# A change to a kernel

A Trainium2 kernel in Tile. Each change is traced through the code before it is run; then its result is given, and at the end why.

## The inputs

From the reference program:

~~~python
D_MODEL = 1024
BATCH = 1
SEQ = 256
DEPTH = 2
CHUNK = 64
Q_BLOCK = 128
N_GROUPS = 4
GROUP_WIDTH = D_MODEL // N_GROUPS
D_MIX = N_GROUPS * GROUP_WIDTH
HEAD_DIM = 64
N_HEADS_G = GROUP_WIDTH // HEAD_DIM
DIFF_D = HEAD_DIM // 2
Q_LORA = 256
KV_LORA = 128
QK_NOPE = 64
QK_ROPE = 32
V_HEAD = HEAD_DIM
ROPE_THETA = 10000.0
IDX_HEADS = 8
IDX_DIM = 32
TOPK_MAX = 256
BAND_CHUNKS = 8
REL_CLIP = 128
D_FF = 2816
N_EXPERTS = 8
TOP_K = 2
D_FF_EXPERT = 3584
N_DENSE = (DEPTH + 1) // 2
N_MOE = DEPTH // 2
EPS = 1e-6
IN_LAYOUT = (
    ('a_q', N_HEADS_G * 2 * DIFF_D), ('a_k', N_HEADS_G * 2 * DIFF_D), ('a_v', N_HEADS_G * 2 * DIFF_D),
    ('b_qd', Q_LORA), ('b_kvd', KV_LORA), ('b_kr', QK_ROPE),
    ('c_q', GROUP_WIDTH), ('c_k', GROUP_WIDTH), ('c_v', GROUP_WIDTH),
    ('c_qi', IDX_HEADS * IDX_DIM), ('c_ki', IDX_DIM), ('c_wi', IDX_HEADS),
    ('d_q', GROUP_WIDTH), ('d_k', GROUP_WIDTH), ('d_v', GROUP_WIDTH),
)
DEPTH_2 = 1
N_HEADS_NA = 8
GRID_W = 64
def setup_inputs(seed=0):
    out = dict(first_inputs(seed))
    for name, value in second_inputs(seed + 1).items():
        if name != "x":
            out[name + "_2"] = value
    return out
def setup_inputs(seed=0):
    import zlib
    import numpy as np
    out = dict(_drawn_inputs(seed))
    spreads = {}
    factors = {'mla_q_norm_g': 8.0, 'band_rel_bias': 2.978, 'ffn2_post_g_2': 3.524}
    for name, (base, spread) in spreads.items():
        noise = np.random.default_rng([zlib.crc32(name.encode()), seed]).standard_normal(out[name].shape)
        drawn = base * np.exp(spread * noise) if base else spread * noise
        out[name] = jnp.asarray(drawn.astype(out[name].dtype))
    for name, factor in factors.items():
        out[name] = (out[name] * factor).astype(out[name].dtype)
    return out
~~~

## The kernel

This version passes the check below. Parts that the changes do not touch are left out, as marked.

~~~python
import math
from contextlib import ExitStack
import concourse.bass as bass
import concourse.tile as tile
from concourse import mybir
from concourse._compat import with_exitstack
F32 = mybir.dt.float32
F32R = mybir.dt.float32r
BF16 = mybir.dt.bfloat16
I32 = mybir.dt.int32
AF = mybir.ActivationFunctionType
ALU = mybir.AluOpType
AX = mybir.AxisListType
D = 1024
T = 128
NEG = -1e30
EPS = 1e-6
D_IN = 3016
D_FF = 2816
FFE = 3584
NE = 8
ADA = 6 * D
W_IN_BLOCKS = ((1696, 2208), (2208, 2504), (1184, 1696), (768, 1184), (0, 512), (512, 768), (2504, 3016))
FF_BLOCKS = ((0, 256),) + tuple((a, a + 512) for a in range(256, D_FF, 512))
FFE_BLOCKS = tuple((a, a + 512) for a in range(0, FFE, 512))
QKV_BLOCKS = tuple((i * 512, i * 512 + 512) for i in range(6))
HALVES = ((0, 512), (512, 1024))
CST_ATT = 4 * 128 + 4 * 256 + 128 + 256
CST_LC = 512
STAGES = 4
MOE_EXTRA = 4
FFN_EXTRA = 4
CST_GEN = 128 * 5 + 128
def up_granules(blocks):
    return [(kg * 4, 4, c0, c1) for c0, c1 in blocks for kg in range(2)]
def down_granules(blocks):
    return [(c0 // 128, (c1 - c0) // 128, n0, n1) for c0, c1 in blocks for n0, n1 in HALVES]
def out_granules():
    return [(kg * 4, 4, n0, n1) for kg in range(2) for n0, n1 in HALVES]
PLANS = {
# ... lines 41 to 49 left out
OFFS = {}
# ... lines 51 to 56 left out
COLS = {}
# ... lines 58 to 63 left out
NCOLS = _n
ROW_GM0, ROW_GF0, ROW_GM1, ROW_GF1, ROW_FIN, ROW_P1, ROW_PM, ROW_P2, ROW_OG = range(9)
@with_exitstack
def kernel_body(ctx: ExitStack, tc: tile.TileContext, a: dict, out: bass.AP):
    nc = tc.nc
    PS = bass.MemoryType.PSUM
    per = ctx.enter_context(tc.tile_pool(name="per", bufs=1))
    stp = ctx.enter_context(tc.tile_pool(name="stp", bufs=STAGES))
    spl = ctx.enter_context(tc.tile_pool(name="spl", bufs=4))
    wk = ctx.enter_context(tc.tile_pool(name="wk", bufs=2))
    psum = ctx.enter_context(tc.tile_pool(name="psum", bufs=4, space=PS))
    def hps(name="hps"):
        return psum.tile([T, 512], F32, tag="h", name=name, bufs=2)
    def pps(name="pps"):
        return psum.tile([T, 512], F32, tag="pj", name=name, bufs=2)
    def aps(name="aps"):
        return psum.tile([T, 512], F32, tag="acc", name=name)
    def small(shape, dt=F32, name="sm", bufs=2):
        return wk.tile(shape, dt, tag=f"{name}{shape[1]}", name=name, bufs=bufs)
    cols = per.tile([T, NCOLS], F32, name="cols")
    nc.scalar.dma_start(cols, a["cols"])
    gen = per.tile([T, CST_GEN], F32, name="gen")
    nc.scalar.dma_start(gen, a["cst_gen"])
    x = [per.tile([T, D], F32, name=f"x{t}") for t in range(2)]
# ... lines 88 to 95 left out
    def col(name):
        s, e = COLS[name]
        return cols[:, s:e]
    extra = {"pool": None, "n": 0, "free": 0}
    def wload(key, flat, i, base=0, pool=None, tag="st"):
        k0, nk, c0, c1 = PLANS[key][i]
        w = c1 - c0
        o = base + OFFS[key][0][i]
        if pool is None:
            pool = stp
            if extra["pool"] is not None:
                extra["n"] += 1
                if extra["n"] > STAGES and extra["n"] % 2:
                    pool, tag = extra["pool"], "sx"
        st = pool.tile([T, 2048], F32, tag=tag, name=tag)
        nc.sync.dma_start(st[:, :nk * w], flat[o:o + T * nk * w].rearrange("(p f) -> p f", p=T))
        return st, nk, w
    def stages(pool):
        extra["pool"] = pool
        extra["n"] = 0
    def wsplit(ld, pool=None, pre=""):
        st, nk, w = ld
        res = []
        for k in range(0, nk, 2):
            n = min(2, nk - k)
            hi = (pool or spl).tile([T, 1024], F32R, tag=pre + "hi", name="hi")
            lo = (pool or spl).tile([T, 1024], F32R, tag=pre + "lo", name="lo")
            src = st[:, k * w:(k + n) * w]
            nc.scalar.copy(hi[:, :n * w], src)
            nc.vector.tensor_tensor(lo[:, :n * w], src, hi[:, :n * w].bitcast(F32), op=ALU.subtract)
            for j in range(n):
                res.append((hi[:, j * w:(j + 1) * w], lo[:, j * w:(j + 1) * w]))
        return res
    def mm3(ps, xh, xl, wh, wl, start, stop):
        nc.tensor.matmul(ps, xh, wh, start=start, stop=False)
        nc.tensor.matmul(ps, xh, wl, start=False, stop=False)
        nc.tensor.matmul(ps, xl, wh, start=False, stop=stop)
    def split_to(hi, lo, src):
        nc.scalar.copy(hi, src)
        nc.vector.tensor_tensor(lo, src, hi.bitcast(F32), op=ALU.subtract)
    def rsqrt(v, y, u, z, r, scale):
        nc.vector.tensor_scalar(y.bitcast(I32), v.bitcast(I32), -0.5, float(0x5F3759DF), op0=ALU.mult, op1=ALU.add)
        def residue():
            if v.shape[-1] == 1:
                nc.vector.scalar_tensor_tensor(u, y, y, v, op0=ALU.mult, op1=ALU.mult)
            else:
                nc.vector.tensor_tensor(u, y, y, op=ALU.mult)
                nc.vector.tensor_tensor(u, u, v, op=ALU.mult)
# ... lines 144 to 150 left out
    def sum_tile(k):
        return small([T, 8], name=f"rs{k}")
    def rstd(s, parts, n, scale=1.0):
        v, y, u, z, r = (s[:, i:i + 1] for i in range(2, 7))
        if parts == 2:
            nc.vector.scalar_tensor_tensor(v, s[:, 0:1], n * EPS, s[:, 1:2], op0=ALU.add, op1=ALU.add)
        else:
            nc.vector.tensor_scalar(v, s[:, 0:1], n * EPS, None, op0=ALU.add)
        rsqrt(v, y, u, z, r, scale * math.sqrt(n))
        return r
    def rms(parts, n, k, scale=1.0):
        s = sum_tile(k)
        for i, p in enumerate(parts):
            j = wk.tile([T, p.shape[-1]], BF16, tag="junk", name="junk", bufs=2, padded_shape=[T, 512])
            nc.scalar.activation(j, p, AF.Square, accum_out=s[:, i:i + 1])
        return rstd(s, len(parts), n, scale)
    def halves(v):
        return [v[:, 0:512], v[:, 512:1024]]
    def norm_y(t):
        r = rms(halves(x[t]), D, f"x{t}")
        y = wk.tile([T, D], F32, tag="y", name="y", bufs=2)
        for h in range(2):
            nc.vector.tensor_scalar(halves(y)[h], halves(x[t])[h], r, None, op0=ALU.mult)
        return y
    def hT_tiles():
        return [(wk.tile([T, 8, T], F32R, tag="hT", name="hTh", bufs=4),
                 wk.tile([T, 8, T], F32R, tag="hT", name="hTl", bufs=4)) for _ in range(2)]
    def norm_tr(t, y):
        ps = []
        for c in range(0, 8, 4):
            p = hps("trn")
            for j in range(4):
                nc.tensor.transpose(p[:, j * T:(j + 1) * T], y[:, (c + j) * T:(c + j + 1) * T], ident)
            ps.append(p)
        return ps
    def norm_ev(t, y, ps, hT, gain, shift=None):
        for c, p in zip((0, 4), ps):
            full = y[:, c * T:(c + 4) * T].rearrange("p (a b) -> p a b", a=4)
# ... lines 189 to 200 left out
            split_to(hT[t][0][:, c:c + 4, :], hT[t][1][:, c:c + 4, :], full)
    def scaled_hT(t, hT, gain):
        for h in range(2):
            p = hps("trx")
            for j in range(4):
                nc.tensor.transpose(p[:, j * T:(j + 1) * T], halves(x[t])[h][:, j * T:(j + 1) * T], ident)
            for j in range(4):
                c, src = 4 * h + j, p[:, j * T:(j + 1) * T]
                g = gain[:, c:c + 1]
                nc.scalar.activation(hT[t][0][:, c, :], src, AF.Copy, scale=g)
                nc.vector.scalar_tensor_tensor(hT[t][1][:, c, :], src, g, hT[t][0][:, c, :].bitcast(F32),
                                               op0=ALU.mult, op1=ALU.subtract)
    def row_rstd(t, k):
        return rms(halves(x[t]), D, f"{k}{t}")
    def norm_hT(t, hT, gain, shift=None):
        y = norm_y(t)
        norm_ev(t, y, norm_tr(t, y), hT, gain, shift)
    s_col = per.tile([T, 8], F32, name="s_col")
    nc.scalar.activation(s_col, col("c"), AF.Silu)
    s_rep = wk.tile([T, 8, T], F32, tag="hT", name="s_rep", bufs=4)
    nc.vector.tensor_copy(s_rep, s_col.unsqueeze(2).to_broadcast([T, 8, T]))
    mods = {}
    def ada(l, sec, on_pe=()):
        base = l * OFFS["ada"][1]
        if on_pe:
            acc = wk.tile([T, D], F32, tag="hT", name="adacc", bufs=4)
        else:
            acc = wk.tile([T, D], F32, tag="y", name="adacc", bufs=2)
        p = [aps(f"adp{h}") for h in range(2)] if on_pe else None
        first = True
# ... lines 231 to 252 left out
        m = per.tile([T, 8], F32, name=f"mod{l}_{sec}")
        mods[l, sec] = m
        if on_pe:
            for h in range(2):
                nc.tensor.matmul(p[h], ones, halves(acc)[h], start=False, stop=True)
            for h in range(2):
                jk = wk.tile([T, 512], BF16, tag="junk", name="adj", bufs=2)
# ... lines 260 to 275 left out
    def load_row(r):
        row = wk.tile([T, D], F32, tag="row", name="row", bufs=2)
        nc.scalar.dma_start(row, a["rows"][r:r + 1, :].to_broadcast([T, D]))
        return row
    def project(hT, key, flat, bi, base=0):
        p = [pps(f"pj{t}") for t in range(2)]
        for kg in range(2):
            ld = wload(key, flat, 2 * bi + kg, base=base)
            w = ld[2]
            ws = wsplit(ld)
            for t in range(2):
                for k in range(4):
                    kk = kg * 4 + k
                    mm3(p[t][:, :w], hT[t][0][:, kk, :], hT[t][1][:, kk, :], *ws[k], kk == 0, kk == 7)
        return [q[:, :w] for q in p]
# ... lines 291 to 293 left out
        def step(kg, t):
            if kg not in ws:
                ws[kg] = [wsplit(wload("w_out", flat, kg * 2 + n, base=base)) for n in range(2)]
            if acc[t] is None:
                acc[t] = [aps(f"o{t}{n}") for n in range(2)]
            for n in range(2):
                for k in range(4):
                    kk = kg * 4 + k
                    mm3(acc[t][n], oT[t][0][:, kk, :], oT[t][1][:, kk, :], *ws[kg][n][k], kk == 0, kk == 7)
            if kg == 1:
                post(t, acc[t])
        return step
    def gated_residual(row):
        def post(t, acc):
            for n in range(2):
                xs = halves(x[t])[n]
                nc.vector.tensor_tensor(acc[n], acc[n], halves(row)[n], op=ALU.mult)
                nc.vector.tensor_tensor(xs, acc[n], xs, op=ALU.add)
        return post
    def normed_residual(row, scale=1.0):
        def post(t, acc):
            r = rms(acc, D, f"p{t}", scale)
            for n in range(2):
                xs = halves(x[t])[n]
                nc.vector.scalar_tensor_tensor(acc[n], acc[n], r, halves(row)[n], op0=ALU.mult, op1=ALU.mult)
                nc.vector.tensor_tensor(xs, acc[n], xs, op=ALU.add)
        return post
    def dense_ffn(hT, w1, w3, w2, post, hook=None, r=None):
        with ExitStack() as es:
            fp = es.enter_context(tc.tile_pool(name="ffp", bufs=2, reuse_waits="tile"))
            stages(es.enter_context(tc.tile_pool(name="ffx", bufs=FFN_EXTRA, reuse_waits="tile")))
# ... lines 325 to 327 left out
            def transposes(b, g, t):
                nw = (FF_BLOCKS[b][1] - FF_BLOCKS[b][0]) // T
                p = hps("gtr")
                for j in range(nw):
                    nc.tensor.transpose(p[:, j * T:(j + 1) * T], g[t][:, j * T:(j + 1) * T], ident)
                gh = fp.tile([T, 512], F32R, tag=f"gh{t}", name="gh")
                gl = fp.tile([T, 512], F32R, tag=f"gl{t}", name="gl")
                split_to(gh[:, :nw * T], gl[:, :nw * T], p[:, :nw * T])
                return gh, gl
            prev = None
            for b in range(nb + 1):
                gT = [None, None]
                if b < nb:
                    w = FF_BLOCKS[b][1] - FF_BLOCKS[b][0]
                    hs = []
                    for wi, flat in enumerate((w1, w3)):
# ... lines 344 to 353 left out
                        if wi == 0:
                            for t in range(2):
                                s = fp.tile([T, 512], F32, tag="s", name="s", bufs=3)
                                nc.scalar.activation(s[:, :w], p[t][:, :w], AF.Silu, scale=r[t] if r else 1.0)
                                hs.append(s)
                        else:
                            g = []
                            for t in range(2):
                                gg = fp.tile([T, 512], F32, tag="g", name="g", bufs=4)
                                if r:
                                    nc.vector.scalar_tensor_tensor(gg[:, :w], p[t][:, :w], r[t], hs[t][:, :w],
                                                                   op0=ALU.mult, op1=ALU.mult)
                                else:
                                    nc.vector.tensor_tensor(gg[:, :w], hs[t][:, :w], p[t][:, :w], op=ALU.mult)
                                g.append(gg)
                else:
                    gT = [transposes(b - 1, prev, t) for t in range(2)]
                if prev is not None:
                    last = b == nb
                    ws = []
                    if last:
                        ws = [wsplit(wload("f2", w2, 2 * (b - 1) + n)) for n in range(2)]
                        order = [(t, n) for t in range(2) for n in range(2)]
                    else:
                        order = [(t, n) for n in range(2) for t in range(2)]
                    for t, n in order:
                        if n == len(ws):
                            ws.append(wsplit(wload("f2", w2, 2 * (b - 1) + n)))
                        for k in range(len(ws[n])):
                            mm3(acc[t][n], gT[t][0][:, k * T:(k + 1) * T], gT[t][1][:, k * T:(k + 1) * T],
                                *ws[n][k], b == 1 and k == 0, last and k == len(ws[n]) - 1)
                        if last and n == 1:
                            post(t, acc[t])
                if b < nb:
                    prev = g
                if hook is not None:
                    hook(b)
    def softmax(t, nk, hs, logits, bias, lg):
        nh = len(hs)
        nm = small([T, nh], name="nm", bufs=3)
        sm = small([T, nh], name="sme", bufs=3)
        rc = small([T, nh], name="rc", bufs=3)
        for i, h in enumerate(hs):
            nc.vector.tensor_tensor_reduce(lg[:, i, :nk], logits(h), bias(h), op0=ALU.add, op1=ALU.min,
                                           scale=-1.0, scalar=3e38, accum_out=nm[:, i:i + 1])
            nc.scalar.activation(lg[:, i, :nk], lg[:, i, :nk], AF.Exp, bias=nm[:, i:i + 1], scale=-1.0,
                                 accum_out=sm[:, i:i + 1])
        nc.vector.reciprocal(rc, sm)
        return rc, sm
    ev = [0]
    def evac(dst, src, act=2):
        ev[0] += 1
        if ev[0] % act:
            nc.scalar.copy(dst, src)
        else:
            nc.vector.tensor_copy(dst, src)
    def transpose_p(ap, pt, lg, idx, nk):
        nkc = nk // T
        per_bank = 4 // nkc
        for i0 in range(0, len(idx), per_bank):
            sub = idx[i0:i0 + per_bank]
            p = hps("ptr")
            for j, i in enumerate(sub):
                for kc in range(nkc):
                    s = (j * nkc + kc) * T
                    nc.tensor.transpose(p[:, s:s + T], lg[:, i, kc * T:(kc + 1) * T], ident)
            evac(pt[:, i0:i0 + len(sub), :nkc, :],
                 p[:, :len(sub) * nk].rearrange("p (a b c) -> p a b c", a=len(sub), b=nkc))
    def pv(po, pt, heads, v, nk):
        nkc = nk // T
        for i, h in enumerate(heads):
            for kc in range(nkc):
                nc.tensor.matmul(po[:, i, :], pt[:, i, kc, :], v(h, kc), start=kc == 0, stop=kc == nkc - 1)
    def per_head(v, n):
        return v.unsqueeze(2).to_broadcast([T, v.shape[-1], n])
    def put_oT(oT, t, ch, o, gcol=None):
        n = o.shape[-1] // T
        p = hps("otr")
        for c in range(n):
            nc.tensor.transpose(p[:, c * T:(c + 1) * T], o[:, c * T:(c + 1) * T], ident)
        src = p[:, :n * T].rearrange("p (c q) -> p c q", c=n)
        if gcol is not None:
            f = o.rearrange("p (c q) -> p c q", c=n)
            nc.scalar.activation(f, src, AF.Copy, scale=gcol)
            src = f
        split_to(oT[t][0][:, ch:ch + n, :], oT[t][1][:, ch:ch + n, :], src)
    def mix1(l, hT, hook, post):
        base = l * OFFS["w_in"][1]
        with tc.tile_pool(name="ap", bufs=1, reuse_waits="tile") as ap:
            att = ap.tile([T, CST_ATT], F32, tag="att", name="att")
            nc.scalar.dma_start(att, a["cst_att"])
            oT = [(ap.tile([T, 8, T], F32R, name=f"oTh{t}"), ap.tile([T, 8, T], F32R, name=f"oTl{t}"))
                  for t in range(2)]
            NK = (128, 256)
            def alibi(t, h):
                return att[:, h * 128:(h + 1) * 128] if t == 0 else att[:, 512 + h * 256:512 + (h + 1) * 256]
            def mask(t):
                return att[:, 1536:1664] if t == 0 else att[:, 1664:1920]
            def dba(t, h):
                return dbias[:, h * 128:(h + 1) * 128] if t == 0 else dbias[:, 512 + h * 256:512 + (h + 1) * 256]
            def nat(bi, w, tag="nat", pad=512):
                p = project(hT, "w_in", a["w_in"], bi, base=base)
                r = []
                for t in range(2):
                    n = ap.tile([T, w], F32, tag=tag, name=f"nat{bi}{t}", bufs=4 if tag == "nat" else 2,
                                padded_shape=[T, pad])
                    nc.scalar.copy(n, p[t])
                    r.append(n)
                hook(bi)
                return r
            def qT_from(srcs, scale, name):
                q = ap.tile([T, 2, 256], F32, tag="qT", name=name, bufs=2)
                for t in range(2):
                    p = hps("qtr")
                    for c in range(2):
                        nc.tensor.transpose(p[:, c * T:(c + 1) * T], srcs[t][:, c * T:(c + 1) * T], ident)
                    nc.scalar.activation(q[:, :, t * T:(t + 1) * T],
                                         p[:, :256].rearrange("p (c q) -> p c q", c=2), AF.Copy, scale=scale)
                return q
            def kbd_from(srcs, name):
                kb = ap.tile([T, 2, 2, 256], F32, tag="kbd", name=name, bufs=4)
                nc.gpsimd.memset(kb, 0.0)
                for t in range(2):
                    p = hps("ktr")
                    for c in range(2):
                        nc.tensor.transpose(p[:, c * T:(c + 1) * T], srcs[t][:, c * T:(c + 1) * T], ident)
                    pc = p[:, :256].rearrange("p (c q) -> p c q", c=2)
                    for g in range(2):
                        evac(kb[g * 64:(g + 1) * 64, :, g, t * T:(t + 1) * T], pc[g * 64:(g + 1) * 64])
                return kb
            def kbd4_from(srcs, name):
                kb = ap.tile([T, 4, 256], F32, tag="kbd", name=name, bufs=4)
                nc.gpsimd.memset(kb, 0.0)
                p = hps("ktr4")
                for t in range(2):
                    nc.tensor.transpose(p[:, t * T:(t + 1) * T], srcs[t], ident)
                for g in range(4):
                    evac(kb[g * 32:(g + 1) * 32, g, :], p[g * 32:(g + 1) * 32, :256])
                return kb
            def pair_logits(t, qT, kb):
                nk = NK[t]
                cache = {}
                def f(h):
                    hp, i = divmod(h, 2)
                    if hp not in cache:
                        p = aps("lgp")
                        nc.tensor.matmul(p[:, :2 * nk].rearrange("p (a b) -> p a b", a=2),
                                         qT[:, hp, t * T:(t + 1) * T], kb[:, hp, :, :nk], start=True, stop=True)
                        cache[hp] = p
                    return cache[hp][:, i * nk:(i + 1) * nk]
                return f
            def lgt(n=4):
                return ap.tile([T, n, 256], F32, tag="lg", name="lg", bufs=2)
            def ptt():
                return ap.tile([T, 2, 2, T], F32, tag="pT", name="pT", bufs=3)
            def onat():
                return ap.tile([T, 256], F32, tag="k1", name="onat", bufs=4)
            def finish(t, ch, lg, rc, v):
                nk = NK[t]
                po = aps("po")[:, :256].rearrange("p (h e) -> p h e", h=4)
                for i in (0, 2):
                    pt = ptt()
                    transpose_p(ap, pt, lg, [i, i + 1], nk)
                    pv(po[:, i:i + 2, :], pt, [i, i + 1], v, nk)
                o = onat()
                nc.vector.tensor_tensor(o.rearrange("p (h e) -> p h e", h=4), po, per_head(rc, 64), op=ALU.mult)
                put_oT(oT, t, ch, o)
            pend = [None]
            def unit(S, P):
                S()
                if pend[0] is not None:
                    pend[0]()
                pend[0] = P
            def flush():
                pend[0]()
                pend[0] = None
            def head_unit(t, ch, logits, bias, v, pre=None):
                nk = NK[t]
                st = {}
                def S():
                    lg = lgt()
                    if pre is not None:
                        pre(lg)
                    st["lg"] = lg
                    st["rc"], _ = softmax(t, nk, range(4), logits(), bias(lg), lg)
                def P():
                    finish(t, ch, st["lg"], st["rc"], v)
                return S, P
            a1 = nat(4, 512)
            a2 = nat(5, 256, "natv", 256)
            lamv = ap.tile([T, 160], F32, tag="k1", name="lamv", bufs=4, padded_shape=[T, 256])
# ... lines 545 to 562 left out
            def a_unit(t, c):
# ... lines 564 to 566 left out
                def S():
                    cache = {}
                    def alog(i):
                        k = i // per_b
                        if k not in cache:
                            p = aps("alg")
                            nc.tensor.matmul(p.rearrange("p (a b) -> p a b", a=per_b), qTa[:, c, t * T:(t + 1) * T],
                                             kba[c][:, k * per_b:(k + 1) * per_b, :nk], start=True, stop=True)
                            cache[k] = p
                        i = i % per_b
                        return cache[k][:, i * nk:(i + 1) * nk]
                    lg = lgt()
                    st["lg"] = lg
                    st["rc"], st["sm"] = softmax(t, nk, range(4), alog, lambda i: alibi(t, c * 2 + i // 2), lg)
                def P():
                    lg, rc = st["lg"], st["rc"]
# ... lines 583 to 595 left out
                    pv(po[:, 2 * c:2 * c + 2, :], pt, range(2),
                       lambda i, kc: a2[kc][:, (c * 2 + i) * 64:(c * 2 + i + 1) * 64], nk)
                    if c == 0:
                        return
# ... lines 600 to 604 left out
                    for h in range(4):
                        j = wk.tile([T, 64], BF16, tag="junk", name="junk", bufs=2, padded_shape=[T, 512])
# ... lines 607 to 620 left out
            for t in range(2):
                krep = ap.tile([T, 4, 32], F32, tag="k1", name="krep", bufs=4, padded_shape=[T, 8, 32])
# ... lines 623 to 626 left out
            for t in range(2):
# ... lines 628 to 630 left out
                sc = ap.tile([T, 256], F32, tag="k1", name="sc", bufs=4)
                first = True
                for c in range(2):
                    nh = 512 // nk
                    for g0 in range(0, 4, nh):
# ... lines 636 to 638 left out
                        rl = ap.tile([T, 512], F32, tag="rl", name="rl", bufs=2)
                        nc.scalar.activation(rl, p, AF.Relu)
                        for g in range(nh):
                            h = c * 4 + g0 + g
                            nc.vector.scalar_tensor_tensor(sc[:, :nk], rl[:, g * nk:(g + 1) * nk], wi[:, h:h + 1],
                                                           mask(t) if first else sc[:, :nk],
                                                           op0=ALU.mult, op1=ALU.add)
                            first = False
                for _ in range(8):
                    m8 = small([T, 8], name="m8")
# ... lines 649 to 653 left out
            ust = stp.tile([T, 2048], F32, tag="st", name="ust")
# ... lines 655 to 658 left out
            qTb = ap.tile([96, 4, 256], F32, tag="kbd", name="qTb", bufs=4)
            kTb = ap.tile([96, 4, 256], F32, tag="kbd", name="kTb", bufs=4)
            vb = []
            def bc(v, n):
                return v.unsqueeze(1).to_broadcast([T, n, v.shape[-1]])
            for t in range(2):
                rp = rope[:, t * 64:(t + 1) * 64]
                cosd, sind = rp[:, 0:32], rp[:, 32:64]
                qy = ap.tile([T, 384], F32, tag="bq", name="qy", bufs=4)
# ... lines 668 to 674 left out
                qyT = ap.tile([T, 384], F32, tag="bq", name="qyT", bufs=4)
                gq = col(f"qn{l}")
                for c in range(3):
                    g = gq[:, c:c + 1] if c < 2 else col(f"kvn{l}")
                    nc.scalar.activation(qyT[:, c * T:(c + 1) * T], p[:, c * T:(c + 1) * T], AF.Copy, scale=g)
                pq = hps("uqp")
# ... lines 681 to 684 left out
                qn = ap.tile([T, 4, 96], F32, tag="bq", name="qn", bufs=4)
                kn = ap.tile([T, 4, 96], F32, tag="bq", name="kn", bufs=4)
                vt = ap.tile([T, 4, 64], F32, tag="vb", name="vb", bufs=2)
# ... lines 688 to 692 left out
                r1 = ap.tile([T, 4, 32], F32, tag="r1", name="r1", bufs=1)
                r2 = ap.tile([T, 4, 32], F32, tag="r2", name="r2", bufs=1)
# ... lines 695 to 709 left out
                def make():
                    nk = NK[t]
                    cache = {}
                    def blog(h):
                        hp, i = divmod(h, 2)
                        if hp not in cache:
                            cache[hp] = aps("blg")
                        sl = cache[hp][:, i * nk:(i + 1) * nk]
                        nc.tensor.matmul(sl, qTb[:, h, t * T:(t + 1) * T], kTb[:, h, :nk], start=True, stop=True)
                        return sl
                    return blog
                return make
            for t in range(2):
                unit(*head_unit(t, 2, b_logits(t), lambda lg, t=t: (lambda h: mask(t)),
                                lambda h, kc: vb[kc][:, h, :]))
            c1 = nat(2, 512)
            qTc = qT_from([c[:, 0:256] for c in c1], 0.125, "qTc")
            kbc = kbd_from([c[:, 256:512] for c in c1], "kbc")
            def c_unit(t):
                nk = NK[t]
                def pre(lg):
                    for h in range(4):
                        nc.vector.tensor_tensor(lg[:, h, :nk], alibi(t, h), sels[t][:, :nk], op=ALU.add)
                return head_unit(t, 4, lambda: pair_logits(t, qTc, kbc), lambda lg: (lambda h: lg[:, h, :nk]),
                                 lambda h, kc: c2[kc][:, h * 64:(h + 1) * 64], pre)
            unit(*c_unit(0))
            d1 = nat(6, 512)
            qTd = qT_from([c[:, 40:296] for c in c3], 0.125, "qTd")
            kbd = kbd_from([c[:, 0:256] for c in d1], "kbdd")
            dbias = stp.tile([T, 2048], F32, tag="st", name="dbias")
            nc.sync.dma_start(dbias[:, 0:4 * 384], a["dbias"][l])
            def d_unit(t):
                return head_unit(t, 6, lambda: pair_logits(t, qTd, kbd), lambda lg: (lambda h: dba(t, h)),
                                 lambda h, kc: d1[kc][:, 256 + h * 64:256 + (h + 1) * 64])
            step = out_proj(oT, a["w_out"], l * OFFS["w_out"][1], post)
            unit(*d_unit(0))
# ... lines 746 to 752 left out
    def moe_gather(mp, rnd, e, posm, yh, yl, gain, shift):
        oh = []
        ps = [hps("gat") for _ in range(2)]
        for t in range(2):
            o = mp.tile([T, T], F32R, tag=f"oh{t}", name="oh")
            pcol = posm[t][:, e:e + 1]
            if rnd:
                pc2 = small([T, 1], name="pc2")
                nc.vector.tensor_scalar(pc2, pcol, float(-T), None, op0=ALU.add)
                pcol = pc2
            nc.vector.tensor_scalar(o, iota, pcol, None, op0=ALU.is_equal)
            oh.append(o)
            for n in range(2):
                for i, src in enumerate((yh[t], yl[t])):
                    nc.tensor.matmul(ps[n], o, src[:, n * 512:(n + 1) * 512], start=t + i == 0, stop=t + i == 2)
        xg = mp.tile([T, D], F32, tag="xg", name="xg", bufs=1)
        for n in range(2):
            nc.scalar.copy(halves(xg)[n], ps[n])
        xh = wk.tile([T, 8, T], F32R, tag="hT", name="xeh", bufs=4)
        xl = wk.tile([T, 8, T], F32R, tag="hT", name="xel", bufs=4)
        for c in range(0, 8, 4):
            p = hps("xtr")
            for j in range(4):
                nc.tensor.transpose(p[:, j * T:(j + 1) * T], xg[:, (c + j) * T:(c + j + 1) * T], ident)
            full = xg[:, c * T:(c + 4) * T].rearrange("p (a b) -> p a b", a=4)
            for j in range(4):
                nc.vector.tensor_scalar(full[:, j, :], p[:, j * T:(j + 1) * T], gain[:, c + j:c + j + 1],
                                        shift[:, c + j:c + j + 1], op0=ALU.mult, op1=ALU.add)
            split_to(xh[:, c:c + 4, :], xl[:, c:c + 4, :], full)
        p = hps("ohT")
        for t in range(2):
            nc.tensor.transpose(p[:, t * T:(t + 1) * T], oh[t].bitcast(F32), ident)
        ohT = mp.tile([T, 256], F32R, tag="ohT", name="ohT")
        nc.scalar.copy(ohT, p[:, :256])
        return xh, xl, ohT
    def moe_pass(mp, rnd, gate, posm, yh, yl, accs, grow, gain, shift, ld_fn, split_fn):
        nb = len(FFE_BLOCKS)
        def gather(e):
            return moe_gather(mp, rnd, e, posm, yh, yl, gain, shift)
        def scatter(e, acc, ohT):
            for n in range(2):
                sl = slice(n * 512, n * 512 + 512)
                eh = mp.tile([T, 512], F32R, tag="eh", name="eyh")
                el = mp.tile([T, 512], F32R, tag="el", name="eyl")
                split_to(eh, el, acc[n])
                for t in range(2):
# ... lines 799 to 801 left out
                    if rnd or e == NE - 1:
                        tmp = mp.tile([T, 512], F32, tag="s", name="est")
                        nc.vector.scalar_tensor_tensor(tmp, p, gate[t][:, e:e + 1], grow[:, sl],
                                                       op0=ALU.mult, op1=ALU.mult)
                        nc.vector.tensor_tensor(x[t][:, sl], x[t][:, sl], tmp, op=ALU.add)
                    elif e == 0:
                        nc.vector.tensor_scalar(accs[t][:, sl], p, gate[t][:, e:e + 1], None, op0=ALU.mult)
                    else:
                        nc.vector.scalar_tensor_tensor(accs[t][:, sl], p, gate[t][:, e:e + 1], accs[t][:, sl],
                                                       op0=ALU.mult, op1=ALU.add)
        def transposes(g):
            p = hps("egt")
            for j in range(4):
                nc.tensor.transpose(p[:, j * T:(j + 1) * T], g[:, j * T:(j + 1) * T], ident)
            gh = mp.tile([T, 512], F32R, tag="gh", name="egh")
            gl = mp.tile([T, 512], F32R, tag="gl", name="egl")
            split_to(gh, gl, p)
            return gh, gl
        def down(acc, e, b, g):
            for n in range(2):
                ws = split_fn(ld_fn("e2", "e2", 2 * b + n, e))
                for k in range(4):
                    mm3(acc[n], g[0][:, k * T:(k + 1) * T], g[1][:, k * T:(k + 1) * T], *ws[k],
                        b == 0 and k == 0, b == nb - 1 and k == 3)
        nxt = gather(0)
        prev = None
        done = None
        for e in range(NE):
            xh, xl, ohT = nxt
            acc = [aps(f"eo{n}") for n in range(2)]
            for b in range(nb):
                s = None
                gT = None
                for wi, nm in enumerate(("e1", "e3")):
                    p = pps(f"eh{wi}")
                    for kg in range(2):
                        ws = split_fn(ld_fn("e1", nm, 2 * b + kg, e))
                        for k in range(4):
                            kk = kg * 4 + k
                            mm3(p, xh[:, kk, :], xl[:, kk, :], *ws[k], kk == 0, kk == 7)
                        if wi == 0 and kg == 0 and prev is not None:
                            gT = transposes(prev[0])
                    if wi == 0:
                        s = mp.tile([T, 512], F32, tag="s", name="es")
                        nc.scalar.activation(s, p, AF.Silu)
                    else:
                        g = mp.tile([T, 512], F32, tag="g", name="eg")
                        nc.vector.tensor_tensor(g, s, p, op=ALU.mult)
                if prev is not None:
                    down(prev[1], prev[2], prev[3], gT)
                if done is not None and b == 1:
                    scatter(*done)
                    done = None
                if b == 0 and e > 0:
                    done = (e - 1, prev[1], prev[4])
                prev = (g, acc, e, b, ohT)
                if b == nb - 3 and e + 1 < NE:
                    nxt = gather(e + 1)
                if rnd == 0 and e == NE - 1 and b == 3:
                    for t in range(2):
                        nc.vector.tensor_tensor(accs[t], accs[t], grow, op=ALU.mult)
                        nc.vector.tensor_tensor(x[t], x[t], accs[t], op=ALU.add)
        down(prev[1], prev[2], prev[3], transposes(prev[0]))
        scatter(prev[2], prev[1], prev[4])
    def moe():
        gain, shift = mods[1, 4], mods[1, 3]
        with tc.tile_pool(name="mo", bufs=1, reuse_waits="tile") as mo:
            yh = [mo.tile([T, D], F32R, name=f"yh{t}") for t in range(2)]
            yl = [mo.tile([T, D], F32R, name=f"yl{t}") for t in range(2)]
            router = mo.tile([T, 8, NE], F32, name="router")
            nc.scalar.dma_start(router, a["router"].rearrange("(c p) n -> p c n", p=T))
            rgain = mo.tile([T, 8, NE], F32, name="rgain")
            nc.vector.tensor_tensor(rgain, router, gain.unsqueeze(2).to_broadcast([T, 8, NE]), op=ALU.mult)
            p = hps("rb")
            for c in range(8):
                nc.tensor.matmul(p[:8, 0:1], router[:, c, :], shift[:, c:c + 1], start=c == 0, stop=c == 7)
            rbias = mo.tile([8, 1], F32, name="rbias")
            nc.scalar.copy(rbias, p[:8, 0:1])
            sel, gate, posm = [], [], []
            for t in range(2):
                y = norm_y(t)
                keep = mo.tile([T, 8, T], F32, tag="keep", name="keep")
                for c in range(0, 8, 4):
                    p = hps("trr")
                    for j in range(4):
                        nc.tensor.transpose(p[:, j * T:(j + 1) * T], y[:, (c + j) * T:(c + j + 1) * T], ident)
                    evac(keep[:, c:c + 4, :], p.rearrange("p (a b) -> p a b", a=4))
                p = pps("rl")
                for c in range(8):
                    nc.tensor.matmul(p[:8, :T], rgain[:, c, :], keep[:, c, :], start=c == 0, stop=c == 7)
                lt = mo.tile([8, T], F32, tag="lt", name="lt", bufs=2)
                nc.vector.tensor_scalar(lt, p[:8, :T], rbias, None, op0=ALU.add)
                p = pps("rlt")
                nc.tensor.transpose(p[:, :8], lt, ident[:8, :8])
                lr = mo.tile([T, 8], F32, name=f"rlog{t}")
                nc.vector.tensor_copy(lr, p[:, :8])
                m8 = small([T, 8], name="rm8")
# ... lines 899 to 904 left out
                s = mo.tile([T, 8], F32, name=f"sel{t}")
                nc.vector.tensor_scalar(s, wkk, -3.3e38, None, op0=ALU.is_lt)
                split_to(yh[t], yl[t], y)
                nm = small([T, 1], name="rnm")
                nc.vector.tensor_scalar(nm, m8[:, 0:1], -1.0, None, op0=ALU.mult)
# ... lines 910 to 915 left out
                g = mo.tile([T, 8], F32, name=f"gate{t}")
                nc.vector.scalar_tensor_tensor(g, ex, e2, s, op0=ALU.mult, op1=ALU.mult)
                sel.append(s)
                gate.append(g)
            for t in range(2):
                p = hps("cum")
# ... lines 922 to 924 left out
                pm = mo.tile([T, 8], F32, name=f"posm{t}")
                nc.vector.tensor_tensor(pm, p[:, :8], sel[t], op=ALU.mult)
                posm.append(pm)
            accs = [wk.tile([T, D], F32, tag="y", name=f"macc{t}", bufs=2) for t in range(2)]
            p = hps("cnt")
            nc.tensor.matmul(p[:, :8], ones, sel[0], start=True, stop=False)
            nc.tensor.matmul(p[:, :8], ones, sel[1], start=False, stop=True)
            mx = mo.tile([T, 1], F32, name="mx")
            nc.vector.tensor_reduce(mx, p[:, :8], axis=AX.X, op=ALU.max)
            mxi = mo.tile([T, 1], I32, name="mxi")
            nc.vector.tensor_copy(mxi, mx)
            early = {}
            for key, nm, i in (("e1", "e1", 0), ("e1", "e1", 1), ("e1", "e3", 0), ("e1", "e3", 1)):
                early[nm, i] = wload(key, a[nm], i)
            split = {k: wsplit(early[k]) for k in (("e1", 0), ("e1", 1))}
            most = nc.values_load(mxi[0:1, 0:1], min_val=0, max_val=256)
            grow = mods[1, 5]
            with tc.If(most > T):
                with tc.tile_pool(name="mq", bufs=1) as mq:
                    moe_pass(mq, 1, gate, posm, yh, yl, accs, grow, gain, shift,
                             lambda key, nm, i, e: wload(key, a[nm], i, base=e * OFFS[key][1], pool=mq, tag="ovs"),
                             lambda ld: wsplit(ld, pool=mq, pre="ov"))
            def load(key, nm, i, e):
                k = (nm, i)
                if e == 0 and k in split:
                    return split.pop(k)
                if e == 0 and k in early:
                    return early.pop(k)
                return wload(key, a[nm], i, base=e * OFFS[key][1])
            with tc.tile_pool(name="mp", bufs=2, reuse_waits="tile") as mp:
                with tc.tile_pool(name="mx", bufs=MOE_EXTRA, reuse_waits="tile") as mxp:
                    stages(mxp)
                    moe_pass(mp, 0, gate, posm, yh, yl, accs, grow, gain, shift, load,
                             lambda ld: ld if isinstance(ld, list) else wsplit(ld))
                    stages(None)
    def mix2(hT, r, then):
        with tc.tile_pool(name="bp", bufs=1, reuse_waits="tile") as ap:
            lc = ap.tile([T, 512], F32, name="lc")
            nc.scalar.dma_start(lc, a["cst_lc"])
            oT = [(ap.tile([T, 8, T], F32R, name=f"o2h{t}"), ap.tile([T, 8, T], F32R, name=f"o2l{t}"))
                  for t in range(2)]
            pend = [None]
            def unit(S, P):
                S()
                if pend[0] is not None:
                    pend[0]()
                pend[0] = P
            po = {}
            vs = []
            def project_nat(bi, dst=None):
                p = project(hT, "qkv", a["qkv"], bi)
                res = []
                for t in range(2):
                    n = ap.tile([T, 512], F32, tag="v2" if dst else "nat", name=f"n2{bi}{t}", bufs=4)
                    nc.scalar.activation(n, p[t], AF.Copy, scale=r[t])
                    res.append(n)
                return res
            def make_unit(g4, t, qT, kb, b3, v):
                grp, hf = divmod(g4, 2)
                st = {}
                def S():
                    cache = {}
                    def lgf(i):
                        hp, j = divmod(i, 2)
                        if hp not in cache:
                            p = aps("lg2")
                            nc.tensor.matmul(p.rearrange("p (a b) -> p a b", a=2), qT[:, hp, t * T:(t + 1) * T],
                                             kb[:, hp, :, :], start=True, stop=True)
                            cache[hp] = p
                        return cache[hp][:, j * 256:(j + 1) * 256]
                    lg = ap.tile([T, 4, 256], F32, tag="lg", name="lg2", bufs=3)
                    st["lg"] = lg
                    st["rc"], _ = softmax(t, 256, range(4), lgf, lambda i: b3[:, t, i, :], lg)
                def P():
                    lg, rc = st["lg"], st["rc"]
                    pt = ap.tile([T, 4, 2, T], F32, tag="pT", name="pT2", bufs=2)
                    transpose_p(ap, pt, lg, list(range(4)), 256)
                    p = aps("po2")[:, :256].rearrange("p (h e) -> p h e", h=4)
                    pv(p, pt, range(4), lambda i, kc: v[kc][:, (hf * 4 + i) * 64:(hf * 4 + i + 1) * 64], 256)
                    if hf == 0:
                        po[t] = ap.tile([T, 512], F32, tag="po", name="po", bufs=3), sum_tile(f"o{t}")
# ... lines 1006 to 1008 left out
                    j = wk.tile([T, 256], BF16, tag="junk", name="junk", bufs=2, padded_shape=[T, 512])
# ... lines 1010 to 1016 left out
            og = ap.tile([T, D], F32, name="og")
# ... lines 1018 to 1020 left out
            def post(t, acc):
                res(t, acc)
                then(t)
# ... lines 1024 to 1027 left out
            for g4 in range(4):
# ... lines 1029 to 1033 left out
                st = stp.tile([T, 2048], F32, tag="st", name="bst")
# ... lines 1035 to 1041 left out
                qT = ap.tile([T, 2, 256], F32, tag="q2", name="q2", bufs=2)
                kb = ap.tile([T, 2, 2, 256], F32, tag="k2", name="k2", bufs=2)
# ... lines 1044 to 1059 left out
    hT = hT_tiles()
# ... lines 1061 to 1064 left out
    for t in range(2):
        if t:
            tr.append(norm_tr(1, ys[1]))
        norm_ev(t, ys[t], tr[t], hT, mods[0, 1], mods[0, 0])
    def chain(*fs):
        def post(t, acc):
            fs[0](t, acc)
            for f in fs[1:]:
                f(t)
        return post
    def mix_hook(todo):
        def hook(bi):
            if todo and bi in (0, 3, 2):
                ada(*todo.pop(0))
        return hook
    def ffn_hook(todo):
        def hook(b):
            if todo and b > 0:
                ada(*todo.pop(0))
        return hook
    def lazy_norm(gain, shift):
        box = []
        def f(t):
            if not box:
                box.append(hT_tiles())
            norm_hT(t, box[0], gain(), shift() if shift else None)
        return f, box
    norm_f0, h_f0 = lazy_norm(lambda: mods[0, 4], lambda: mods[0, 3])
    norm_m1, h_m1 = lazy_norm(lambda: mods[1, 1], lambda: mods[1, 0])
    mix1(0, hT, mix_hook([(0, 2), (0, 4), (0, 3)]),
         chain(lambda t, acc: gated_residual(mods[0, 2])(t, acc), norm_f0))
    dense_ffn(h_f0[0], a["f1"], a["f3"], a["f2"],
              chain(lambda t, acc: gated_residual(mods[0, 5])(t, acc), norm_m1),
              ffn_hook([(0, 5), (1, 1), (1, 0), (1, 2), (1, 4), (1, 3)]))
    mix1(1, h_m1[0], mix_hook([(1, 5)]), lambda t, acc: gated_residual(mods[1, 2])(t, acc))
    moe()
    fin = load_row(ROW_FIN)
    def deferred(gain, k):
        hT, r = [], [None, None]
        def f(t):
            if not hT:
                hT.extend(hT_tiles())
            scaled_hT(t, hT, gain)
            r[t] = row_rstd(t, k)
        return f, hT, r
    fgain = per.tile([T, 8], F32, name="fgain")
    nc.vector.tensor_tensor(fgain, col("fin"), col("pre1"), op=ALU.mult)
    hT, r1 = hT_tiles(), []
# ... lines 1113 to 1125 left out
    dense_ffn(h_f2, a["h1"], a["h3"], a["h2"],
              chain(normed_residual(load_row(ROW_P2), 0.5),
                    lambda t: nc.sync.dma_start(out[t * T:(t + 1) * T, :], x[t])), r=r_f2)
def _constants():
    import numpy as np
# ... lines 1131 to 1156 left out
def _t5_bucket(rel):
    import numpy as np
    n = np.abs(rel)
    large = 8 + (np.log(np.maximum(n, 1).astype(np.float32) / np.float32(8))
                 / np.float32(math.log(1024 / 8)) * np.float32(8)).astype(np.int32)
    large = np.minimum(large, 15)
    return np.where(rel > 0, 16, 0) + np.where(n < 8, n, large)
def _pack(w, key):
    import numpy as np
    parts = []
    for k0, nk, c0, c1 in PLANS[key]:
        parts.append(w[k0 * 128:(k0 + nk) * 128, c0:c1].reshape(nk, 128, c1 - c0).transpose(1, 0, 2).reshape(-1))
    return np.concatenate(parts)
def _layout(inp):
# ... lines 1171 to 1174 left out
    def cv(v):
        return v.reshape(-1, 128).T
# ... lines 1177 to 1179 left out
    cc += [np.tile(i["diff_norm_g"][l], 2)[:, None] for l in range(2)]
# ... lines 1181 to 1195 left out
    st = np.clip(qc - 8, 0, 48)
# ... lines 1197 to 1213 left out
    for n, w, k in (("e1", "moe_w1", "e1"), ("e3", "moe_w3", "e1"), ("e2", "moe_w2", "e2")):
        r[n] = np.concatenate([_pack(i[w][0, e], k) for e in range(NE)])
    wq = i["w_qkv_2"][0]
    c = [(0, 256), (1024, 1280), (2048, 2560), (256, 512), (1280, 1536),
# ... lines 1218 to 1221 left out
def kernel(**inputs):
# ... lines 1223 to 1227 left out
    for name, v in _layout(inputs).items():
        arrays[f"in_{name}_dram"] = v
        aps[name] = nc.dram_tensor(f"in_{name}_dram", v.shape, mybir.dt.from_np(v.dtype), kind="ExternalInput").ap()
    out = nc.dram_tensor("out_0_dram", (256, D), F32, kind="ExternalOutput").ap()
# ... lines 1232 to 1236 left out
~~~

## The check

Each version is built for the chip and then run in the instruction-level simulator with its race detector on. The run must end, and the outputs must be finite and agree with the reference within bounds. A version can fail by a data race, a semaphore race, a deadlock, NaN or inf, wrong values, a read of memory that it has not written, or a refusal by the build. The simulator fills memory that was never written with NaN and refuses most reads of bytes that still belong to an earlier tile. Tile gives a tile its slot at its first write; tiles of one tag take their slots in the order in which the code first writes them, while other ready work may be reordered; a deadlock over slots is found when the kernel is built. The race detector takes semaphore waits and drains, with what follows from them, as order. Queue order serves between TensorE's matmuls and transposes, except in the row-tile case below; on another engine it does not order a compute instruction's write after an earlier compute instruction's read, whatever the distance. It also counts as data races, when nothing orders them, two engines on one PSUM bank and 32-partition quadrant, reads included; two matmuls from different row tiles of one tiling mode into one bank and quadrant; and two Pool instructions in which different Q7 cores both read or both write the same 16 partitions, the cores being counted from each operand's start partition. A wait on an engine's compute instruction covers its earlier compute instructions. Most reads of SBUF or PSUM bytes last written under another tensor's name are refused, padding included.

## Change 1, to the kernel above

~~~diff
--- before.py
+++ after.py
@@ -785,7 +785,7 @@
         ohT = mp.tile([T, 256], F32R, tag="ohT", name="ohT")
         nc.scalar.copy(ohT, p[:, :256])
         return xh, xl, ohT
-    def moe_pass(mp, rnd, gate, posm, yh, yl, accs, grow, gain, shift, ld_fn, split_fn):
+    def moe_pass(mp, rnd, gate, posm, yh, yl, accs, grow, gain, shift, ld_fn, split_fn, first=None):
         nb = len(FFE_BLOCKS)
         def gather(e):
             return moe_gather(mp, rnd, e, posm, yh, yl, gain, shift)
@@ -823,7 +823,7 @@
                 for k in range(4):
                     mm3(acc[n], g[0][:, k * T:(k + 1) * T], g[1][:, k * T:(k + 1) * T], *ws[k],
                         b == 0 and k == 0, b == nb - 1 and k == 3)
-        nxt = gather(0)
+        nxt = first or gather(0)
         prev = None
         done = None
         for e in range(NE):
@@ -937,8 +937,9 @@
             for key, nm, i in (("e1", "e1", 0), ("e1", "e1", 1), ("e1", "e3", 0), ("e1", "e3", 1)):
                 early[nm, i] = wload(key, a[nm], i)
             split = {k: wsplit(early[k]) for k in (("e1", 0), ("e1", 1))}
+            grow = mods[1, 5]
+            first = moe_gather(mo, 0, 0, posm, yh, yl, gain, shift)
             most = nc.values_load(mxi[0:1, 0:1], min_val=0, max_val=256)
-            grow = mods[1, 5]
             with tc.If(most > T):
                 with tc.tile_pool(name="mq", bufs=1) as mq:
                     moe_pass(mq, 1, gate, posm, yh, yl, accs, grow, gain, shift,
@@ -955,7 +956,7 @@
                 with tc.tile_pool(name="mx", bufs=MOE_EXTRA, reuse_waits="tile") as mxp:
                     stages(mxp)
                     moe_pass(mp, 0, gate, posm, yh, yl, accs, grow, gain, shift, load,
-                             lambda ld: ld if isinstance(ld, list) else wsplit(ld))
+                             lambda ld: ld if isinstance(ld, list) else wsplit(ld), first)
                     stages(None)
     def mix2(hT, r, then):
         with tc.tile_pool(name="bp", bufs=1, reuse_waits="tile") as ap:
~~~

### Trace

1. The hunks in order.
 - `moe_pass` gains a parameter `first=None`.
 - `nxt = first or gather(0)` replaces `nxt = gather(0)`.
 - In `moe`, `grow = mods[1, 5]` moves up. `first = moe_gather(mo, 0, 0, ...)` is issued before `values_load` and the `tc.If`. It adds tags `oh0`, `oh1`, `xg`, `ohT` to pool `mo`, takes two of the four `hT` slots of `wk`, and uses PSUM tag `h`.
 - The round-0 call passes `first`; the round-1 call does not.

2. Python values. `first` is the tuple `(xh, xl, ohT)`, a non-empty tuple and so true; no tile is tested for truth. Round 1 sees `None` and still gathers with `rnd=1`. `grow` is a dictionary lookup that emits no instruction, and `gain`, `shift` are bound at the head of `moe`. Nothing is unbound.

3. Operands of the early gather. `posm[t]` is written by `tensor_tensor(pm, p[:, :8], sel[t])`, and `yh`, `yl` by `split_to(yh[t], yl[t], y)`, all above the new call. `iota` and `ident` already serve the old gather. The one-hot is `[128,128]`, `ps[n]` is one 512-column bank, `xg` is `[128,1024]`, and `ohT` columns 0:256 are filled from `p[:, :256]`. PSUM goes only to Scalar and Vector. In each `gat` bank the four matmuls start at `t + i == 0`. Only engines already used here appear, and every byte read is written under its own name.

4. What round 0 reads later. For e=0, `xh, xl, ohT = nxt` takes the early tiles. `scatter` at e=1, b=1 reads the `ohT` from `mo`, which outlives both `mp` and `mx`. Its tag has one slot in `mo`, and no other `mo.tile` in the printed lines claims that tag. Does `gather(1)` overwrite it? It allocates from `mp`, so no.

5. The `hT` ring in round 0: first 2 + gather(1) 2 = 4 slots. gather(2), at e=1, b=4, needs those of e=0, whose last reader was e=0, b=6. This is the earlier rhythm.

6. The `hT` ring inside the `If`. `first` is read only after the `If`, so its two slots stay held throughout. Round-1 gather(0) takes the other two. At e=0, b = 7-3 = 4, gather(1) is issued and its `xeh`, `xel` find no free slot. Is this a cycle? The slots free after the up matmuls of e=0, b=5 and b=6, which the code writes later. Other ready work may go ahead, so the question is whether b=5 or b=6 needs anything that gather(1) holds.

7. Tracing that dependence.
 - PSUM `h` has two slots. The two `gat` tiles leave through `nc.scalar.copy(halves(xg)[n], ps[n])`. Each `xtr` tile leaves through `tensor_scalar(full[:, j, :], p...)` into `xg`, before the `hT` write of its own columns. The second `xtr` writes other columns of `xg` than the first `split_to` reads.
 - The `ohT` PSUM tile waits for the single `mq` slot until scatter(0) at e=1, b=1. That wait exists without the change and leaves one `h` slot for `egt`.
 - So b=5 and b=6 get `egt`, `gh`, `gl`, `g`, `s`, `pj` and the `ov` weights with no need of `xeh` of gather(1). After b=6 the slots free, the splits run, and e=1 starts.
 - `mq` already relies on such reordering: `wsplit` writes two `ovhi` tiles in a one-slot tag before the matmuls that release the first are issued.
 
 A middle trip, gather(4) at e=3, waits likewise for b=6 of e=3. At e=7 no gather is issued. The cost is lost overlap, not a cycle.

8. Other rings at the `If`. `early` holds the four `st` slots and `split` the four `hi` and four `lo`, but round 1 loads through `mq` tags `ovs`, `ovhi`, `ovlo`. The early gather uses none of these. `accs` share tag `y` and are untouched by it.

9. Space, in bytes per partition, for round 0.
 - `stp` 32768, `spl` 32768, `mx` 32768.
 - `mp`: `oh` 2048, `xg` 4096, `ohT` 2048, `eh`, `el`, `s`, `g`, `gh`, `gl` 24576, in all 32768.
 - `wk`: `hT` 16384, `y` 8192, `row` 8192, `junk` 2048, in all 34816.
 - `per`: `gen` 3072 and `x` 8192, in all 11264.
 - `mo`: `yh`, `yl` 16384, `keep` 4096, `lt` 1024, router pair 512, about 350 of small tiles.
 
 These give about 199500, and the new tiles add 4096+512+512+1024 = 6144, so about 205700. The Trainium skill gives about 208 KiB usable, 212992. About 7 KB remains for `cols`, the mods, the small tags and left-out `per` lines. The printed small tiles are 32 bytes or so each, so the sum fits, though the unseen part cannot be closed.

10. Values. The early gather computes the same one-hot from the same inputs, and round 1 changes only `x`, which `moe_gather` does not read. The result is equal.

11. Weighing. The riskiest new access is round-1 gather(1) into `hT`; the `tensor_scalar` into `full`, which empties PSUM before the slot is needed, closes it. Residual doubt lies in slot scheduling and space. A pass is forecast.

Verdict before the run: it passes the check (chance of passing: 76 in 100).

### Result

The version deadlocked.

~~~text
DeadlockException: Deadlock detected!
Tile hi_14223 (needed by I-14225, InstTensorCopy from kernel.py::124) is waiting for a slot of tag 'hi' (without tag= or offset=, a tile's tag is its name) of pool 'spl' (bufs=4); all of that tag's slots are held by hi_5202, hi_5206, hi_5210, hi_5214.
Tile row_23068 (needed by I-23069, InstDMACopy from kernel.py::278) is waiting for a slot of tag 'row' (without tag= or offset=, a tile's tag is its name) of pool 'wk' (bufs=2); all of that tag's slots are held by row_22946, row_3996.
Tile st_14322 (needed by I-14323, InstDMACopy from kernel.py::111) is waiting for a slot of tag 'st' (without tag= or offset=, a tile's tag is its name) of pool 'stp' (bufs=4); all of that tag's slots are held by st_14266, st_14297, st_5198, st_5200.
Tile xeh_5303 (needed by I-5278, BassTileConditionalBlock from kernel.py::943) is waiting for a slot of tag 'hT' of pool 'wk' (bufs=4); only 2 of that tag's slots are held (by xeh_5235, xel_5236), but this control-flow block can't start until as many are free as its body uses.
If the tiles on a line above must be live at the same time, raise bufs= for their tag or give some of them another tag.
  line 1233, in kernel: with tile.TileContext(nc) as tc:
~~~

## Trying a fix

The last tile line names the `hT` ring: `xeh_5303` belongs to the conditional block at 943, which cannot start until as many slots are free as its body uses. `bufs=4`, and `xeh_5235`, `xel_5236` hold two. They are the early `first` pair, read only by round 0 after the `If`; the round-1 body uses four. So the block waits for readers that come behind it. The `hi` and `st` lines, and likely the `row` line, are later work stuck behind it. The added call `first = moe_gather(mo, 0, 0, ...)` set this off. Round 1 must stop drawing on that ring. Moving `first` into `mo` would cost 8192 bytes in the tight round-0 layout; `mq` has room, because it closes before `mp` and `mx` open.

~~~diff
--- before.py
+++ after.py
@@ -769,6 +769,7 @@
         for n in range(2):
             nc.scalar.copy(halves(xg)[n], ps[n])
-        xh = wk.tile([T, 8, T], F32R, tag="hT", name="xeh", bufs=4)
-        xl = wk.tile([T, 8, T], F32R, tag="hT", name="xel", bufs=4)
+        hp = mp if rnd else wk
+        xh = hp.tile([T, 8, T], F32R, tag="hT", name="xeh", bufs=4)
+        xl = hp.tile([T, 8, T], F32R, tag="hT", name="xel", bufs=4)
         for c in range(0, 8, 4):
             p = hps("xtr")
~~~

With `rnd` set, `hp` is `mq`, so the block asks for no `wk` `hT` slot and the early pair may stay live across it. Round 0 keeps its four-slot rhythm. `mq` grows from about 34816 to 51200 bytes, below the 65536 of `mp` plus `mx`, so the peak should not rise. The remaining risk is the 6144 bytes that change 1 itself adds to `mo`, beside left-out tiles, or a second slot wait hidden behind this one. Chance of passing: 80 in 100.

The patched version passed the check.

The run confirms that moving round 1's `xeh` and `xel` into `mq` removes the deadlock and that the space fits; the patched version was not run on a chip. It cures the fault and keeps all of change 1, for 16384 more bytes in `mq`. "Round 1 must stop drawing on that ring" is too strong: moving `first` into `mo` instead would free the ring too, if its 8192 bytes fit.

## Why change 1 failed

The last line of the message points to the rule: per tag, slots for the whole body of a `tc.If`, at most `bufs`, have to be free or already held by its own tiles before the block starts, so those that the body itself would release do not count. Before change 1, round 0's `gather(0)` came after the block, and no expert pair held `hT` across it.

On a chip. The build stops while the instructions are being ordered, so no program exists and nothing reaches a chip.

The trace in hindsight. Step 6 asked the right question, whether `first` holding two `hT` slots across the `If` closes a cycle. It then assumed "Round-1 gather(0) takes the other two", as if the block could start with only two slots free. Step 7 built on this by letting b=5 and b=6 free slots inside a body that never started. The printed code gave the count: 2 + 4 against 4.

Step 8 compared the `st`, `hi` and `lo` tiles held at the `If` with round 1's tags, but did not make that comparison for `hT`. Its statement that `early` holds the four `st` slots is also wrong: the two `e1` tiles are last read by the `wsplit` calls before the block.

Step 11 repeated the per-instruction argument, naming the right ring with the wrong closing line. The conclusion of step 9 holds: the patched version, with the new `mo` tiles in place, was built and passed.

To carry over. When work is hoisted above a Tile `If`, add, per tag, the slots held by tiles that are written before the block, not used in it and still read after it to those the whole body uses, and compare the sum with `bufs`. The block needs them before it starts, so releases inside the body do not help it enter.
